# A change to a kernel

A Trainium2 kernel in Tile. Each change is traced through the code before it is run; then its result is given, and at the end why.

## The inputs

From the reference program:

~~~python
D_MODEL = 1024
BATCH = 1
SEQ = 1024
DEPTH = 2
CHUNK = 64
N_A_LAYERS = DEPTH // 2
N_B_LAYERS = DEPTH - N_A_LAYERS
A_HEADS = 8
A_HEAD_K = 128
A_HEAD_V = 128
A_QK_WIDTH = A_HEADS * A_HEAD_K
A_V_WIDTH = A_HEADS * A_HEAD_V
A_CONV = 4
A_CONV_WIDTH = 2 * A_QK_WIDTH + A_V_WIDTH
A_IN_WIDTH = 2 * A_QK_WIDTH + 2 * A_V_WIDTH + 2 * A_HEADS
B_HEADS = 16
B_HEAD_DIM = 64
B_WIDTH = B_HEADS * B_HEAD_DIM
LEFT_CHUNKS = 8
BAND = (LEFT_CHUNKS + 1) * CHUNK
REL_CLIP = 256
FFN_DIM = 2816
FFN_CONV = 3
EPS = 1e-6
NEG_INF = -1e30
kernel_name = "yoco_gdn_chunkattn_convffn"
_drawn_inputs = setup_inputs
def setup_inputs(seed: int = 0) -> dict:
    key = jax.random.key(seed)
    ks = jax.random.split(key, 22)
    def nrm(k, shape, scale):
        return jax.random.normal(k, shape, jnp.float32) * scale
    dt = jnp.exp(jax.random.uniform(ks[5], (N_A_LAYERS, A_HEADS), jnp.float32,
                                    minval=math.log(1e-3), maxval=math.log(1e-1)))
    return {
        "x": nrm(ks[0], (BATCH, SEQ, D_MODEL), 1.0),
        "a_norm": 1.0 + nrm(ks[1], (N_A_LAYERS, D_MODEL), 0.02),
        "a_w_in": nrm(ks[2], (N_A_LAYERS, D_MODEL, A_IN_WIDTH), D_MODEL ** -0.5),
        "a_conv": nrm(ks[3], (N_A_LAYERS, A_CONV, A_CONV_WIDTH), A_CONV ** -0.5),
        "a_A_log": jnp.log(jax.random.uniform(ks[4], (N_A_LAYERS, A_HEADS), jnp.float32, minval=1.0, maxval=16.0)),
        "a_dt_bias": dt + jnp.log(-jnp.expm1(-dt)),
        "a_out_norm": 1.0 + nrm(ks[6], (N_A_LAYERS, A_HEAD_V), 0.02),
        "a_w_out": nrm(ks[7], (N_A_LAYERS, A_V_WIDTH, D_MODEL), A_V_WIDTH ** -0.5),
        "kv_norm": 1.0 + nrm(ks[8], (D_MODEL,), 0.02),
        "w_kv": nrm(ks[9], (D_MODEL, 2 * B_WIDTH), D_MODEL ** -0.5),
        "b_norm": 1.0 + nrm(ks[10], (N_B_LAYERS, D_MODEL), 0.02),
        "b_w_q": nrm(ks[11], (N_B_LAYERS, D_MODEL, B_WIDTH), D_MODEL ** -0.5),
        "b_rel_bias": nrm(ks[12], (N_B_LAYERS, B_HEADS, 2 * REL_CLIP + 1), 0.1),
        "b_w_out": nrm(ks[13], (N_B_LAYERS, B_WIDTH, D_MODEL), B_WIDTH ** -0.5),
        "f_norm": 1.0 + nrm(ks[14], (DEPTH, D_MODEL), 0.02),
        "f_w_up": nrm(ks[15], (DEPTH, D_MODEL, 2 * FFN_DIM), D_MODEL ** -0.5),
        "f_conv": nrm(ks[16], (DEPTH, FFN_CONV, 2 * FFN_DIM), FFN_CONV ** -0.5),
        "f_conv_b": nrm(ks[17], (DEPTH, 2 * FFN_DIM), 0.01),
        "f_w_down": nrm(ks[18], (DEPTH, FFN_DIM, D_MODEL), FFN_DIM ** -0.5),
        "final_norm": 1.0 + nrm(ks[19], (D_MODEL,), 0.02),
    }
def setup_inputs(seed=0):
    import zlib
    import numpy as np
    out = dict(_drawn_inputs(seed))
    spreads = {}
    factors = {'a_out_norm': 4.458,
     'kv_norm': 8.0,
     'b_norm': 8.0,
     'b_rel_bias': 7.741,
     'f_norm': 2.961,
     'f_conv_b': 6.054,
     'final_norm': 2.838}
    for name, (base, spread) in spreads.items():
        noise = np.random.default_rng([zlib.crc32(name.encode()), seed]).standard_normal(out[name].shape)
        drawn = base * np.exp(spread * noise) if base else spread * noise
        out[name] = __import__('jax').numpy.asarray(drawn.astype(out[name].dtype))
    for name, factor in factors.items():
        out[name] = (out[name] * factor).astype(out[name].dtype)
    return out
~~~

## The kernel

This version passes the check below. Parts that the changes do not touch are left out, as marked.

~~~python
from collections import deque
from contextlib import ExitStack
import concourse.bass as bass
import concourse.tile as tile
from concourse import mybir
from concourse.masks import make_identity
from concourse._compat import with_exitstack
F32 = mybir.dt.float32
F32R = mybir.dt.float32r
I32 = mybir.dt.int32
AF = mybir.ActivationFunctionType
ALU = mybir.AluOpType
AX = mybir.AxisListType
P = 128
SEQ = 1024
KT = 8
HALF = 512
NH_A = 8
NH_B = 16
FP = 22
# ... lines 21 to 38 left out
):
    nc = tc.nc
    SB = dict(reuse_waits="tile")
    PS = dict(space=bass.MemoryType.PSUM, reuse_waits="tile")
    const = ctx.enter_context(tc.tile_pool(name="const", bufs=1))
    actp = ctx.enter_context(tc.tile_pool(name="actp", bufs=1))
# ... lines 45 to 69 left out
    epst = const.tile([P, 1], F32, name="epst")
# ... lines 71 to 79 left out
    def split_w(raw, shape, fold=None, on_act=False):
        n = 4 if fold is not None and not on_act else 1
        cut = [slice(i * shape[1] // n, (i + 1) * shape[1] // n) for i in range(n)]
# ... lines 83 to 89 left out
        hi = wp.tile(shape, F32R, name="whi", tag="whi")
        lo = wp.tile(shape, F32R, name="wlo", tag="wlo")
# ... lines 92 to 95 left out
    def load_w(src, c0, k0=0, nk=KT, w=P, fold=None, on_act=False):
# ... lines 97 to 100 left out
    def dense(ps, wt, wcol, rh, rl, ks, s, first=True, last=True):
        hi, lo = wt
# ... lines 103 to 109 left out
    def hs(s):
        return slice(s * HALF, (s + 1) * HALF)
# ... lines 112 to 174 left out
    def dense_gen(load, post):
        wt = load()
        for s in range(2):
            ps = pacc.tile([P, HALF], F32, name="acc", tag="acc", bufs=3)
            for i in range(KT):
                dense(ps, wt, 0, xh, xl, FULL[i : i + 1], s, first=i == 0, last=i == KT - 1)
                yield
            post(s, ps)
    def split_act(dst, src, s, k):
        nc.scalar.copy(dst[0][k][s], src)
        (nc.vector if k % 2 == 0 else nc.gpsimd).tensor_tensor(dst[1][k][s], src, dst[0][k][s].bitcast(F32), op=ALU.subtract)
    rsn = const.tile([P, 2, 8], F32, name="rsn")
    def sum_in_acts(s):
        return actp.tile([P, HALF], F32, name="nacc", tag=f"xl5_{s}")
    env = {"acc": sum_in_acts}
# ... lines 190 to 201 stand in the diff
        rs = rsn[:, s]
        nc.scalar.activation(rs, pss[:, 0:8], AF.Sqrt, scale=1.0 / SEQ, bias=epst)
# ... lines 204 to 220 stand in the diff
        def start():
            act_tiles((0, 1), acts)
            wv.mark("acts")
            for s in range(2):
                for k in range(soon):
                    early(k, s)
            return
            yield
        def go_on():
            begin()
            for k in range(soon, n):
# ... lines 232 to 234 left out
            yield
        def sums(jobs):
            jobs = [(wt, s, h[m][:, hs(s)], alloc(), m) for wt, m, s in jobs]
            begun = False
            for wt, s, hm, ps, m in jobs:
                begun = residual(m, s, hm, ps)
                if begun:
                    yield
            for i in range(n):
                for wt, s, hm, ps, m in jobs:
                    dense(ps, wt, 0, *acts, ks[i : i + 1], s, first=i == 0 and not begun, last=i == n - 1)
                    yield
            for wt, s, hm, ps, m in jobs:
                if begun:
                    nc.vector.tensor_copy(hm, ps)
                else:
                    nc.vector.tensor_tensor(hm, ps, hm, op=ALU.add)
        def first_parts():
            a, b = [load_w(w, m * P, nk=n) for m in range(2)]
            yield from sums([(a, 0, 0), (a, 0, 1), (b, 1, 0)])
            yield from sums([(b, 1, 1)])
        def part(m, halves):
            wt = load_w(w, m * P, nk=n)
            for s in halves:
                yield from sums([(wt, m, s)])
        def rest(s):
            w_ = 1024 // (KT - n)
            it = norm_steps(h, s, g, normed, keep=True)
            for c in range(KT - n):
                wt = load_w(w, c * w_, k0=n, nk=KT - n, w=w_)
                for m in range(c * w_ // P, (c + 1) * w_ // P):
                    ps = alloc()
                    dense(ps, wt, m * P - c * w_, *acts, [(k - n, k) for k in range(n, KT)], s)
                    yield
                    nc.vector.tensor_tensor(h[m][:, hs(s)], ps, h[m][:, hs(s)], op=ALU.add)
                    nc.sync.dma_start(out=d_r[m][:, hs(s)], in_=h[m][:, hs(s)])
                    next(it)
# ... lines 272 to 274 left out
            def go():
                t0 = wv.now
                next(it)
                yield
                wv.late.append((lambda: True, lambda: t0 + 3, it))
# ... lines 280 to 295 left out
    pacc = main_ps.enter_context(tc.tile_pool(name="pacc", bufs=3, **PS))
    pchain = main_ps.enter_context(tc.tile_pool(name="pchain", bufs=2, **PS))
    paux = main_ps.enter_context(tc.tile_pool(name="paux", bufs=3, **PS))
# ... lines 299 to 302 left out
    with ExitStack() as ph:
        wp = ph.enter_context(tc.tile_pool(name="wp0", bufs=2, **SB))
        dp = ph.enter_context(tc.tile_pool(name="dp", bufs=1, **SB))
# ... lines 306 to 311 left out
        dq = early_dp.enter_context(tc.tile_pool(name="dq", bufs=1, side="right", **SB))
# ... lines 313 to 333 left out
        def project(m, dst, key, need=()):
            dd = []
            def post(s, ps):
                if s == 0:
                    dd.append(dst())
                    dd.append(dp.tile([P, 4], F32, name="halo", tag="halo", bufs=2))
# ... lines 340 to 420 left out
        def invert_blocks(g):
            d_m, d_u = d_ms[g], d_us[g]
            B = dq.tile([64, 32, 32], F32, name="B", tag="B", bufs=1)
            tmp = dq.tile([64, 1024], F32, name="Btmp", tag="Btmp", bufs=1)
            nc.sync.dma_start(out=B, in_=d_m.rearrange("a s c b j i -> (a s c b) j i"))
            nc.gpsimd.memset(B.rearrange("p j i -> p (j i)")[:, 0:1024:33], 1.0)
            def column(i):
                t_ = tmp[:, 0 : i * i].rearrange("p (c j) -> p c j", c=i)
# ... lines 429 to 446 left out
        def merge(hd, s):
# ... lines 448 to 459 left out
            X = dp.tile([P, 4, 32], F32, name="X", tag="X", bufs=1)
# ... lines 461 to 571 left out
        def take_x(i):
            if i % 2 == 0:
                t_ = dp.tile([P, 2, SEQ], F32, name="xt", tag="kq", bufs=4)
                x_tiles.extend(t_[:, j] for j in range(2))
            nc.sync.dma_start(out=x_tiles[i], in_=x[i * P : (i + 1) * P, :])
        def norm_x(i):
            t_ = x_tiles[i]
            jk = dq.tile([P, SEQ], F32, name="xj", tag="vT", bufs=2)
# ... lines 580 to 661 left out
                    ps = pacc.tile([P, HALF], F32, name="acc", tag="acc", bufs=3)
# ... lines 663 to 702 left out
        def after(key, n):
            return lambda: wv.at[key] + n
# ... lines 705 to 723 left out
        ring = []
        def spare():
            if not ring:
                for _ in range(2):
                    t_ = dp.tile([P, 2, SEQ], F32, name="spare", tag="kq", bufs=4)
# ... lines 729 to 732 left out
        env["aux"] = lambda name: paux.tile([P, HALF], F32, name=name, tag="pa")
# ... lines 734 to 753 left out
        with tc.manual_schedule(engines={mybir.EngineType.PE}):
# ... lines 755 to 761 left out
            for _ in range((1, 1, 2, 0)[1]):
                gate_z(next(zs))
# ... lines 764 to 766 left out
            for g in range(4):
                if g < 2:
                    queue_kq(g + 2)
                    queue_v(g + 2)
                    for _ in range((1, 1, 2, 0)[2 + g]):
                        gate_z(next(zs))
                if g == 2:
                    for hd in zs:
                        gate_z(hd)
                    acts, normed, tails = queue_out(
                        a_w_out, h, 6, 6, d_r0, add_x, early_yz, wv.has(("chain", 2, 1)), lambda s: wv.has(("act", 6, s), ("act", 7, s)), g_f[:, 0],
                        lambda: pacc.tile([P, HALF], F32, name="acco", tag="acc", bufs=3),
# ... lines 779 to 783 left out
            for g in range(4):
                for s in range(2):
                    wv.until(wv.has(*[(w, hd, s) for w in ("prep", "merged") for hd in pair(g)]), *((2, 1.0, 0.8) if g + s == 0 else (1.4, 1.2, 1.2)))
                    for c in range(4 * s, 4 * s + 4):
                        its = [step(hd, c, st, *parts[hd, s], Us[hd, s]) for hd in pair(g)]
                        while its:
                            for it in list(its):
                                try:
                                    next(it)
                                except StopIteration:
                                    its.remove(it)
# ... lines 795 to 799 left out
    def two_tiles(wts, tail):
        pss = [[pacc.tile([P, HALF], F32, name="acc", tag="u", bufs=4) for _ in range(2)] for _ in wts]
        for s in range(2):
            for n, (ps, wt) in enumerate(zip(pss, wts)):
                for i in range(KT):
                    dense(ps[s], wt, 0, xh, xl, FULL[i : i + 1], s, first=i == 0, last=i == KT - 1)
                    if (n, i) in ((0, 6), (1, 3)):
                        next(tail, None)
            for _ in tail:
                pass
            yield pss
    def ffn(layer, h, hp, xs, tail, d_r, last):
        w_up, w_dn = f_w_up[layer], f_w_down[layer]
        sub, add = ALU.subtract, ALU.add
        tt = lambda eng, o, a, b, op: eng.tensor_tensor(o, a, b, op=op)
# ... lines 815 to 822 stand in the diff
            jobs.setdefault(max(i, 0), []).append((rank, f))
        def cut(src, ring):
            hi, lo = [wf.tile([P, HALF], F32R, name=ring + x, tag=ring + x, bufs=3 if ring == "u" else 2) for x in "hl"]
            nc.scalar.copy(hi, src)
            tt(nc.gpsimd, lo, src, hi.bitcast(F32), sub)
            return hi, lo
        def triple(ps, w, x, cw, first, last):
            mm(ps, w[0][:, cw], x[0], start=first, stop=False, skip_group_check=True)
            mm(ps, w[0][:, cw], x[1], start=False, stop=False, skip_group_check=True)
            mm(ps, w[1][:, cw], x[0], start=False, stop=last, skip_group_check=True)
        kc = [slice(k * P, (k + 1) * P) for k in range(4)]
        lo4, hi4 = range(4), range(4, 8)
        own = lambda ks, s: [(xs[0][k][s], xs[1][k][s]) for k in ks]
# ... lines 836 to 862 stand in the diff
            k0, m = 4 * (q % 10 - 1), j if q < 20 else FP + j
            nc.sync.dma_start(out=t_, in_=w_up[k0 * P : (k0 + 4) * P, m * P : (m + 1) * P].rearrange("(k p) m -> p k m", p=P))
            raw[j, q] = t_.rearrange("p k m -> p (k m)")
        def operand(j, n):
            a = lambda q: raw[j, q]
            if n == 7:
                tt(nc.vector, a(21), a(11), a(21), sub)
            elif n == 6:
                tt(nc.vector, a(21), a(22), a(21), sub)
            elif n == 5:
                tt(nc.vector, a(11), a(21), a(11), add)
            elif n == 3:
                tt(nc.vector, a(12), a(12), a(21), sub)
            ops[j, n] = cut(a({1: 11, 2: 12, 7: 21, 6: 21, 5: 11, 4: 22, 3: 12}[n]), "u")
        pre, conv_t, hid, keep, bank = {}, {}, {}, {}, {}
# ... lines 878 to 881 left out
        def taps(j, v, step, c0=0, c1=SEQ):
            w, m = cf[:, layer, FP * v + j, :], FP * v + j
            if (j, v) not in conv_t:
                conv_t[j, v] = tp.tile([P, SEQ], F32, name=("gate", "val")[v], tag=("gate", "val")[v])
            t_, p_ = conv_t[j, v], pre[j][v]
            if step == 0:
                nc.scalar.activation(t_[:, c0:c1], p_[:, c0:c1], AF.Identity, scale=w[:, 2:3], bias=cfb[:, layer, m : m + 1])
            else:
                a = max(c0, step)
                nc.vector.scalar_tensor_tensor(t_[:, a:c1], p_[:, a - step : c1 - step], w[:, 2 - step : 3 - step], t_[:, a:c1], op0=ALU.mult, op1=ALU.add)
        def silu(j, c0=0, c1=SEQ):
            nc.scalar.activation(conv_t[j, 0][:, c0:c1], conv_t[j, 0][:, c0:c1], AF.Silu)
        def gated(j, c0=0, c1=SEQ):
            tt(nc.vector, conv_t[j, 1][:, c0:c1], conv_t[j, 1][:, c0:c1], conv_t[j, 0][:, c0:c1], ALU.mult)
        def hidden(j, c0=0, c1=SEQ):
            if j not in hid:
                if j == FP - 1:
                    hid[j] = [fin.tile([P, SEQ], F32R, name=f"hid{i}", tag=f"hid{i}") for i in "hl"]
                else:
                    hid[j] = [hp.tile([P, SEQ], F32R, name=f"hid{i}", tag=f"h{layer + 1}_{2 * (j % 3) + n}") for n, i in enumerate("hl")]
            (hh, hl), v_ = hid[j], conv_t[j, 1]
            nc.scalar.copy(hh[:, c0:c1], v_[:, c0:c1])
            tt(nc.vector, hl[:, c0:c1], v_[:, c0:c1], hh[:, c0:c1].bitcast(F32), sub)
        def product(j, n):
# ... lines 906 to 908 left out
            for k in range(4):
                triple(bank[j, o], ops[j, n], X[n][k], kc[k], o == n and k == 0, k == 3)
        def after(j, n):
            p_ = bank[j, {2: 1, 4: 7, 3: 5}.get(n, n)]
            g_, v_ = new_pre(j)
            if n == 1:
                keep[j] = tp.tile([P, HALF], F32, name="keep", tag="keep", bufs=2)
                nc.scalar.copy(keep[j], p_)
            elif n == 6:
                tt(nc.vector, keep[j], p_, keep[j], add)
                keep[j, 7] = tp.tile([P, HALF], F32, name="keep7", tag="keep7")
                tt(nc.vector, keep[j, 7], bank[j, 7], keep[j], add)
            elif n == 5:
                tt(nc.vector, v_[:, HALF:SEQ], p_, keep[j, 7], add)
            elif n == 2:
                nc.scalar.copy(g_[:, 0:HALF], p_)
            elif n == 4:
                tt(nc.vector, v_[:, 0:HALF], p_, keep[j], add)
            elif n == 3:
                tt(nc.vector, g_[:, HALF:SEQ], p_, keep[j], add)
        pos, dpos = {}, {}
        def step(key, f):
            pos[key] = len(seq)
            seq.append(f)
        ops0 = {}
        first_ps = {}
        def plain(i):
            def f():
# ... lines 937 to 957 stand in the diff
                step((j, s + 1), lambda j=j, n=n: product(j, n))
                i = pos[j, s + 1]
                at(i - 2, lambda j=j, n=n: operand(j, n))
                due[i] = (j, n)
# ... lines 962 to 977 stand in the diff
        for q in (11, 12, 21, 22):
            load(0, q)
        for q in (11, 21, 22):
            load(1, q)
        at(0, lambda: [ops0.__setitem__((r, c), cut(raw[0, 10 * (r + 1) + c + 1], "d" if (r, c) == (1, 1) else "u")) for r, c in ((0, 0), (0, 1), (1, 0), (1, 1))], 0)
# ... lines 983 to 1003 stand in the diff
                lambda: (taps(FP - 1, 0, 2, c0, c1), silu(FP - 1, c0, c1), gated(FP - 1, c0, c1), hidden(FP - 1, c0, c1)),
# ... lines 1005 to 1011 stand in the diff
        at(end, half(0, HALF)[0], 2)
        at(end + 1, half(0, HALF)[1], 2)
# ... lines 1014 to 1027 stand in the diff
                nc.sync.dma_start(out=hr, in_=d_r[u])
            else:
                for c in range(2):
# ... lines 1031 to 1037 stand in the diff
                        x_ = [t_[:, hs(s)] for t_ in hid[2 * g + i]]
                        o = i * 256 + (u % 2) * P
                        triple(ps[:, hs(s)], w_, x_, slice(o, o + P), i == 0, i == 1)
                return
            for t in range(4):
                o_ = ps[:, t * 256 : (t + 1) * 256]
                if g == 0:
                    for c in range(2):
                        nc.tensor.matmul(o_[:, c * P : (c + 1) * P], hrs[g, u][:, c * HALF + t * P : c * HALF + (t + 1) * P], ident, is_transpose=True, start=t % 2 == 0 and c == 0, stop=False, skip_group_check=True)
            for t in range(4):
                o_ = ps[:, t * 256 : (t + 1) * 256]
                tk = slice((4 * (u % 2) + t) * P, (4 * (u % 2) + t + 1) * P)
                for i in range(2):
                    hh, hl = [x_[:, tk] for x_ in hid[2 * g + i]]
                    c = slice(i * 256, (i + 1) * 256)
                    mm(o_, hh, w_[0][:, c], start=i == 0 and g > 0, stop=False, skip_group_check=True)
                    mm(o_, hh, w_[1][:, c], start=False, stop=False, skip_group_check=True)
                    mm(o_, hl, w_[0][:, c], start=False, stop=i == 1, skip_group_check=True)
        def down_sum(g, u):
            hr = hrs[g, u]
            if g == 0 and layer == 1:
                nc.scalar.copy(hr, dps[g, u])
            else:
# ... lines 1061 to 1074 stand in the diff
            t_ = wf.tile([P, nk, w], F32, name="fr", tag=next(raws), bufs=2)
            nc.sync.dma_start(out=t_, in_=w_dn[k0 * P : (k0 + nk) * P, c0 : c0 + w].rearrange("(k p) m -> p k m", p=P))
            fw[key] = t_.rearrange("p k m -> p (k m)")
        k0 = 2 * NG
        fh, fps, norms = {}, {}, []
        n0 = len(seq)
        if layer == 0:
            order = [(0, m) for m in range(KT)] + [(1, m) for m in range(KT)]
            ring = lambda s, m: "d" if s == 0 and m in (3, 4) else "u"
            halves = {}
            def part(s, m, ks):
                def f():
                    if ks[0] == 0:
                        if s == 0 and m in (3, 4):
                            if not halves:
                                halves[0] = pacc.tile([P, SEQ], F32, name="pf", tag="d", bufs=2)
                            fps[s, m] = halves[0][:, hs(m - 3)]
                        else:
                            fps[s, m] = pacc.tile([P, HALF], F32, name="pf", tag="u", bufs=4)
                    for k in ks:
                        triple(fps[s, m], fw[s, m], [t_[:, hs(s)] for t_ in hid[k0 + k]], kc[k], k == 0, k == 3)
                return f
            def closing(s, m):
                def f():
                    tt(nc.vector, fh[m][:, hs(s)], fps[s, m], fh[m][:, hs(s)], add)
                    if m == 0:
                        norms.append(norm_steps(fh, s, None, last))
                    next(norms[s])
                    nc.sync.dma_start(out=d_h[m][:, hs(s)], in_=fh[m][:, hs(s)])
                    if s == 1:
                        for _ in range(1 if m < 2 else 2):
                            next(norms[0], None)
                return f
            for m in range(5):
                step(("f", 0, m, 0), part(0, m, range(3)))
            for m in range(5):
                step(("f", 0, m), part(0, m, range(3, 4)))
            for s, m in order[5:]:
# ... lines 1113 to 1120 stand in the diff
                    fh[m] = fin.tile([P, SEQ], F32, name=f"h{m}", tag=f"h{m}")
# ... lines 1122 to 1139 stand in the diff
                def f():
                    ps = fps[t] = pacc.tile([P, SEQ], F32, name="pf", tag="d", bufs=2)
                    for c in range(2):
                        for k in range(2):
                            hh, hl = [x_[:, t * P : (t + 1) * P] for x_ in hid[k0 + k]]
                            hi, lo = fw[k, c]
                            mm(ps[:, hs(c)], hh, hi, start=k == 0, stop=False)
# ... lines 1147 to 1165 stand in the diff
                for _, f in sorted(jobs.pop(i, ()), key=lambda j_: j_[0]):
                    f()
                if i < len(seq):
                    seq[i]()
        assert not jobs
        left.close()
        return right, norms[1] if norms else None
    main_ps.close()
    main_ps = ctx.enter_context(ExitStack())
    pacc = main_ps.enter_context(tc.tile_pool(name="pacc1", bufs=1, **PS))
    env["aux"] = lambda name: pacc.tile([P, SEQ], F32, name=name, tag="d", bufs=2)
    d_h = [dram.tile([P, SEQ], F32, name=f"d_h{k}") for k in range(KT)]
    xb = ([[None, None] for _ in range(KT)], [[None, None] for _ in range(KT)])
    ctx_f, tail0 = ffn(0, h, hp, normed, tails[0], d_r0, xb)
    ctx_o = ctx.enter_context(ExitStack())
    wp = ctx_o.enter_context(tc.tile_pool(name="wp1", bufs=2, **SB))
    xh, xl = xb
    first = two_tiles([load_w(w_kv, 0, fold=g_kv, on_act=True), load_w(b_w_q, 0, fold=g_b, on_act=True)], tail0)
    next(first)
    ctx_f.close()
    ctx_h.close()
    d_o = [dram.tile([P, SEQ], F32, name=f"d_o{k}") for k in range(KT)]
    with ExitStack() as ph:
        odd = ctx_o.enter_context(tc.tile_pool(name="bp1", bufs=1, **SB))
        bp = ph.enter_context(tc.tile_pool(name="bp", bufs=1, **SB))
        early_bp = ExitStack()
        even = early_bp.enter_context(tc.tile_pool(name="bp0", bufs=1, side="right", **SB))
# ... lines 1193 to 1200 left out
        def queue_kv(p):
            own = [(slice(64 * a, 64 * a + 64), slice(64 - 64 * a, 128 - 64 * a)) for a in range(2)]
            kv = kvs[p] = {}
            def post_k(s, ps):
                if s == 0:
                    kv["k"] = [(odd if p % 2 else even).tile([P, SEQ], F32R, name="kA", tag="kA", bufs=2) for _ in range(2)]
                c, kA = hs(s), kv["k"]
                for a, (r, r2) in enumerate(own):
                    nc.scalar.copy(kA[a][r, c], ps[r])
                    nc.vector.tensor_tensor(kA[a][r2, c], ps[r], kA[a][r, c].bitcast(F32), op=ALU.subtract)
            def post_q(s, ps):
                if s == 0:
                    kv["q"] = [(odd if p % 2 else even).tile([P, SEQ], F32R, name="qA", tag="qA", bufs=2) for _ in range(2)]
                    kv["ql"] = q_low(p % 2)
                c, qA, qL = hs(s), kv["q"], kv["ql"]
                for a, (r, r2) in enumerate(own):
                    nc.scalar.activation(qA[a][r, c], ps[r], AF.Copy, scale=0.125)
# ... lines 1218 to 1221 left out
            def turn(s, vt):
# ... lines 1223 to 1225 left out
                for a in range(2):
                    vs = kv["v"][a][:, 4 * s : 4 * s + 4, :]
                    src = pv[:, :, 64 * a : 64 * a + 64]
# ... lines 1229 to 1248 left out
        def bias_tile(hd):
            b = bp.tile([P, 640], F32, name="bt", tag="bt", bufs=3)
            src = bass.AP(b_bias.tensor, b_bias.offset + hd * 767, [[1, P], [1, 640]])
# ... lines 1252 to 1255 left out
        def scores(a, t, kA, qA, qL, bt):
# ... lines 1257 to 1261 left out
            k0 = (t - nk + 1) * P
# ... lines 1263 to 1275 left out
        def attend(a, tp, kv, sc, oT, more, tail):
# ... lines 1277 to 1324 left out
            for b0 in range(0, len(blocks), 2):
                bl = blocks[b0 : b0 + 2]
                p_ = turn(bl)
# ... lines 1328 to 1331 left out
                tail = lambda b0=b0, bl=bl, p_=p_: apply(b0, bl, *p_)
            last = tail
            def end():
# ... lines 1335 to 1337 left out
        def units():
            for p in range(8):
                oT = (odd if p % 2 else even).tile([P, SEQ], F32, name="oT", tag="oT", bufs=1)
                bts = [bias_tile(2 * p)]
                for a, tp in [(i % 2, i // 2) if p == 7 else (i // 4, i % 4) for i in range(8)]:
                    if a == len(bts):
                        bts.append(bias_tile(2 * p + 1))
                    yield p, a, tp, oT, bts[a]
        def score_steps(u, sc):
            p, a, tp, _, bt = u
# ... lines 1348 to 1355 left out
        env["aux"] = lambda name: pB.tile([P, HALF], F32, name=name, tag="pt", bufs=2)
# ... lines 1357 to 1371 left out
        def last_act(oT, s):
# ... lines 1373 to 1375 left out
            yield
        wv = Weave()
        queue_kv(0)
        main_ps.close()
        pB = ph.enter_context(tc.tile_pool(name="pB", bufs=1, **PS))
        pacc = ph.enter_context(tc.tile_pool(name="paccB", bufs=1, **PS))
        with tc.manual_schedule(engines={mybir.EngineType.PE}):
            for p in range(1, 8):
                queue_kv(p)
            acts, normed, tails = queue_out(
                b_w_out, h, 7, 6, d_r1, add_h, early_o, wv.has(("o", 5)), lambda s: wv.has(("act", s)), g_f[:, 1],
                lambda: pacc.tile([P, HALF], F32, name="acco", tag="acc", bufs=3),
                begin, wv.has(("o", 6)), 4, 3)
            ahead = deque()
            us = units()
            def look():
                u = next(us, None)
                if u is not None:
                    sc = []
                    ahead.append((u, sc))
                    return score_steps(u, sc)
                return iter(())
            for _ in range(2):
                for _ in look():
                    wv.fill(2)
            tail = None
            while ahead:
                (p, a, tp, oT, _), sc = ahead.popleft()
# ... lines 1404 to 1406 left out
                def more():
                    i = next(hook)
                    if i < 6 and (1, 0, 1, 0, 0, 0)[i]:
                        next(steps, None)
                    wv.fill((1.8, 1, 2, 1.7, 2.2, 1)[min(i, 5)])
                tail = attend(a, tp, kvs[p], sc, oT, more, tail)
                def close(tail=tail, p=p, a=a, tp=tp, oT=oT):
                    tail()
                    if p == 7 and a == 1 and tp % 2 == 1:
                        wv.late.append((wv.has("acts"), lambda: 0, last_act(oT, tp // 2)))
                    if p < 7 and (a, tp) == (1, 3):
                        nc.sync.dma_start(out=d_o[p], in_=oT)
                        wv.mark(("o", p))
                tail = close
                for _ in steps:
                    more()
            tail()
            wv.until(lambda: not (wv.dense or wv.short or wv.late), 3)
    ctx_o.close()
    pacc = ctx.enter_context(tc.tile_pool(name="pacc2", bufs=1, **PS))
# ... lines 1427 to 1442 stand in the diff
def _lay(i):
    import numpy as np
    def colv(a, n):
        return np.asarray(a).reshape(n, P).T
    c = [
        np.asarray(i["a_conv"])[0].reshape(4, 24, P).transpose(2, 1, 0).reshape(P, -1),
        np.asarray(i["f_conv"]).reshape(2, 3, 44, P).transpose(3, 0, 2, 1).reshape(P, -1),
        np.asarray(i["f_conv_b"]).reshape(2, 44, P).transpose(2, 0, 1).reshape(P, -1),
        colv(i["a_norm"], 8),
        colv(i["f_norm"], 16),
# ... lines 1453 to 1459 left out
    bias = np.pad(rb, ((0, 0), (0, 639 - 256)), mode="edge")[:, 256 - 127 :]
    d = {
# ... lines 1462 to 1469 left out
        "b_bias": bias,
# ... lines 1471 to 1474 left out
def kernel(**inputs):
# ... lines 1476 to 1483 left out
    for name, a in laid.items():
        arrays[f"in_{name}_dram"] = a
        args.append(nc.dram_tensor(f"in_{name}_dram", a.shape, _mybir.dt.from_np(a.dtype), kind="ExternalInput").ap())
# ... lines 1487 to 1491 left out
~~~

## The check

Each version is built for the chip and then run in the instruction-level simulator with its race detector on. The run must end, and the outputs must be finite and agree with the reference within bounds. A version can fail by a data race, a semaphore race, a deadlock, NaN or inf, wrong values, a read of memory that it has not written, or a refusal by the build. The simulator fills memory that was never written with NaN and refuses most reads of bytes that still belong to an earlier tile. Tile gives a tile its slot at its first write; tiles of one tag take their slots in the order in which the code first writes them, while other ready work may be reordered; a deadlock over slots is found when the kernel is built.

## Change 1, to the kernel above

~~~diff
--- before.py
+++ after.py
@@ -190,12 +190,15 @@
     hp = wp = None
     def norm_steps(h, s, g, dst, keep=False):
         acc = env["acc"](s)
+        before = None
         for k in range(KT):
             sq = acc if k == 0 else env["tmp"]()
             nc.scalar.activation(sq, h[k][:, hs(s)], AF.Square)
-            if k > 0:
-                nc.vector.tensor_tensor(acc, acc, sq, op=ALU.add)
-            yield
+            if before is not None:
+                nc.vector.tensor_tensor(acc, acc, before, op=ALU.add)
+            before = sq if k > 0 else None
+            yield
+        nc.vector.tensor_tensor(acc, acc, before, op=ALU.add)
         pss = env["aux"]("pss")
         for t in range(4):
             mm(pss[:, 2 * t : 2 * t + 2], acc[:, t * P : (t + 1) * P], ones[:, 0:2], start=True, stop=True)
@@ -204,17 +207,25 @@
         nc.vector.reciprocal(rs, rs)
         yield
         act_tiles((s,), dst)
+        def low(t_, k):
+            eng = (nc.gpsimd if k < 4 else nc.vector) if keep and s == 1 else (nc.vector if k % 2 == 0 else nc.gpsimd)
+            eng.tensor_tensor(dst[1][k][s], t_, dst[0][k][s].bitcast(F32), op=ALU.subtract)
         psb = env["aux"]("psb")
         for t in range(4):
             mm(psb[:, t * P : (t + 1) * P], rs[:, 2 * t : 2 * t + 1].broadcast_to([P, P]), ident, start=True, stop=True)
+        before = None
         for k in range(KT):
             t_ = h[k][:, hs(s)] if keep else env["tmp"]()
             if g is None:
                 nc.vector.tensor_tensor(t_, psb[:, 0:HALF], h[k][:, hs(s)], op=ALU.mult)
             else:
                 nc.vector.scalar_tensor_tensor(t_, h[k][:, hs(s)], g[:, k : k + 1], psb[:, 0:HALF], op0=ALU.mult, op1=ALU.mult)
-            split_act(dst, t_, s, k)
-            yield
+            nc.scalar.copy(dst[0][k][s], t_)
+            if before is not None:
+                low(*before)
+            before = t_, k
+            yield
+        low(*before)
     wv = None
     def queue_out(w, h, n, soon, d_r, residual, early, start_need, late_need, g, alloc, begin, begin_need, both, delay):
         ks = FULL[:n]
@@ -815,8 +826,9 @@
         d_hu = [dram.tile([P, SEQ], F32, name=f"d_hu{layer}_{u}") for u in range(KT)]
         left, right = ExitStack(), ExitStack()
         tp = left.enter_context(tc.tile_pool(name=f"ft{layer}", bufs=1, **SB))
-        wf = left.enter_context(tc.tile_pool(name=f"fw{layer}", bufs=1, **SB))
-        xt = right.enter_context(tc.tile_pool(name=f"xt{layer}", bufs=1, side="right", **SB))
+        wf = right.enter_context(tc.tile_pool(name=f"fw{layer}", bufs=1, side="right", **SB))
+        ctx_x = ExitStack()
+        xt = ctx_x.enter_context(tc.tile_pool(name=f"xt{layer}", bufs=1, **SB))
         NG = 9 if layer == 0 else 10
         seq, jobs = [], {}
         def at(i, f, rank=1):
@@ -836,27 +848,38 @@
         more = lambda n: [tuple(xt.tile([P, HALF], F32R, name=f"x{n}{i}{k}", tag=f"x{n}{i}{k}") for i in "hl") for k in range(4)]
         X = {1: own(lo4, 0), 2: own(hi4, 0)}
         b = lambda k, s: h[k][:, hs(s)]
-        def split(n, k, src):
-            d = X[n][k]
-            nc.scalar.copy(d[0], src)
-            tt(nc.vector if k % 2 else nc.gpsimd, d[1], src, d[0].bitcast(F32), sub)
-        def sums32():
+        def high(n, k, src):
+            nc.scalar.copy(X[n][k][0], src)
+        def low(n, k, src, eng):
+            tt(eng, X[n][k][1], src, X[n][k][0].bitcast(F32), sub)
+        def sums3():
             for k in range(4):
                 tt(nc.vector, b(k, 1), b(4 + k, 1), b(k, 1), sub)
+        def sums2():
+            for k in range(4):
                 tt(nc.vector, b(k, 0), b(k, 1), b(k, 0), add)
-                split(6, k, b(k, 0))
-        def sums3():
+                high(6, k, b(k, 0))
+        def lows2():
             for k in range(4):
-                X[7].append(tuple(actp.tile([P, HALF], F32R, name=f"x7{i}{k}", tag=f"x{i}{k}_1") for i in "hl"))
-                split(7, k, b(k, 1))
-        def sums41():
+                low(6, k, b(k, 0), nc.vector)
+        def parts3():
+            X[7] = [tuple(actp.tile([P, HALF], F32R, name=f"x7{i}{k}", tag=f"x{i}{k}_1") for i in "hl") for k in range(4)]
+            for k in range(4):
+                high(7, k, b(k, 1))
+            for k in range(4):
+                low(7, k, b(k, 1), nc.vector if k % 2 else nc.gpsimd)
+        def sums1():
+            for k in range(4):
+                tt(nc.vector, b(4 + k, 1), b(4 + k, 1), b(k, 0), sub)
+                high(5, k, b(4 + k, 1))
+            for k in range(4):
+                low(5, k, b(4 + k, 1), nc.vector)
+        def sums4():
             for k in range(4):
                 tt(nc.vector, b(4 + k, 0), b(4 + k, 0), b(k, 0), sub)
-                tt(nc.vector, b(k, 0), b(4 + k, 1), b(k, 0), sub)
-                split(5, k, b(k, 0))
-        def sums4():
+                high(4, k, b(4 + k, 0))
             for k in range(4):
-                split(4, k, b(4 + k, 0))
+                low(4, k, b(4 + k, 0), nc.gpsimd if k % 2 else nc.vector)
         raw, ops = {}, {}
         def load(j, q):
             t_ = wf.tile([P, 4, P], F32, name=f"r{q}", tag=f"r{q}", bufs=1 if q == 12 else 2)
@@ -937,21 +960,20 @@
                 s, r, c = ((0, 0, 0), (0, 0, 1), (0, 1, 0), (0, 1, 1), (1, 0, 0), (1, 1, 0), (1, 0, 1), (1, 1, 1))[i]
                 if c == 0:
                     first_ps[s, r] = pacc.tile([P, HALF], F32, name="pu0", tag="u", bufs=4)
-                if i == 3:
-                    next(tail)
                 if i == 4:
-                    for _ in tail:
-                        pass
-                    X[7], X[3] = [], own(hi4, 1)
+                    X[3] = own(hi4, 1)
                 x_ = own((lo4, hi4)[c], s)
                 for k in range(4):
                     triple(first_ps[s, r], ops0[r, c], x_[k], kc[k], c == 0 and k == 0, c == 1 and k == 3)
-                    if i == 1 and k == 2:
+                    if (i, k) == (0, 3):
                         next(tail)
+                    if (i, k) == (1, 1):
+                        for _ in tail:
+                            pass
             return f
         for i in range(8):
             step((0, i), plain(i))
-        spread = lambda n, lo: [lo + (i * n) // 8 for i in range(8)]
+        units = lambda g: (0, 2, 4, 6, 1, 3, 5, 7) if g == 9 else range(KT)
         due = {}
         for j in range(1, FP):
             for s, n in enumerate((1, 7, 2, 6, 5, 4, 3) if j == 1 else (1, 7, 6, 5, 2, 4, 3)):
@@ -962,16 +984,16 @@
                 t_ = 7 * j + s
                 for g in range(NG):
                     t0 = 7 * (2 * g + 2) + 6
-                    offs = [0, 2, 3, 5, 6, 8, 9, 11] if g < 9 else [1, 3, 5]
-                    for u, o in enumerate(offs):
+                    offs = [0, 2, 3, 5, 6, 8, 9, 11] if g < 9 else [0, 2, 3, 5, 6]
+                    for u, o in zip(units(g), offs):
                         if t_ == t0 + o and j < FP:
                             step(("d", g, u), lambda g=g, u=u: down(g, u))
         for g in range(NG):
-            for u in range(KT):
+            for u in units(g):
                 if ("d", g, u) not in pos:
                     step(("d", g, u), lambda g=g, u=u: down(g, u))
         for i, (j, n) in due.items():
-            at(i + 1, lambda j=j, n=n: after(j, n), 0)
+            at(i + 1 if (j, n) != (1, 2) else i + 4, lambda j=j, n=n: after(j, n), 0)
         end = pos[FP - 1, 7]
         def nx(j, s):
             return pos[j + 1, s] if j + 1 < FP else end + s
@@ -983,21 +1005,23 @@
         for i, (s, r) in ((2, (0, 0)), (4, (0, 1)), (7, (1, 0)), (8, (1, 1))):
             at(i, lambda s=s, r=r: nc.scalar.copy(new_pre(0)[r][:, hs(s)], first_ps[s, r]), 0)
         X[6], X[5], X[4] = more("t2"), more("t1"), more("t4")
-        at(5, sums32, 0)
-        at(6, sums3, 0)
-        at(7, sums41, 0)
+        at(2, sums3, 1)
+        at(3, sums2, 1)
+        at(4, lows2, 1)
+        at(6, parts3, 2)
+        at(7, sums1, 2)
         at(8, sums4, 2)
         at(5, lambda: load(1, 12), 3)
         for j in range(1, FP - 1):
             for q, s in ((21, 2), (11, 3), (22, 4), (12, 7)):
                 at(pos[j, s], lambda j=j, q=q: load(j + 1, q), 3)
         for j in range(FP - 1):
-            at(pos[j, 7] if j else 9, lambda j=j: (taps(j, 1, 0), taps(j, 1, 1)), 2)
-            at(nx(j, 1) if j else 9, lambda j=j: (taps(j, 1, 2), taps(j, 0, 0)), 2)
-            at(nx(j, 2) if j else 10, lambda j=j: taps(j, 0, 1), 2)
-            at(nx(j, 3) if j else 11, lambda j=j: (taps(j, 0, 2), silu(j)), 2)
-            at(nx(j, 4), lambda j=j: gated(j), 2)
-            at(nx(j, 5), lambda j=j: hidden(j), 2)
+            at(pos[j, 7] if j else 10, lambda j=j: (taps(j, 1, 0), taps(j, 1, 1)), 2)
+            at(nx(j, 1) if j else 11, lambda j=j: (taps(j, 1, 2), taps(j, 0, 0)), 2)
+            at(nx(j, 2) if j else 11, lambda j=j: taps(j, 0, 1), 2)
+            at(nx(j, 3) if j else 12, lambda j=j: (taps(j, 0, 2), silu(j)), 2)
+            at(nx(j, 4) if j else 13, lambda j=j: gated(j), 2)
+            at(nx(j, 5) if j else 13, lambda j=j: hidden(j), 2)
         def half(c0, c1):
             return (
                 lambda: (taps(FP - 1, 1, 0, c0, c1), taps(FP - 1, 1, 1, c0, c1), taps(FP - 1, 1, 2, c0, c1), taps(FP - 1, 0, 0, c0, c1), taps(FP - 1, 0, 1, c0, c1)),
@@ -1005,7 +1029,7 @@
             )
         def open_fin():
             nonlocal fin
-            right.close()
+            ctx_x.close()
             fin = right.enter_context(tc.tile_pool(name=f"fin{layer}", bufs=1, side="right", **SB))
         fin = None
         at(end + 1, open_fin, 0)
@@ -1014,14 +1038,17 @@
         at(end + 2, lambda: (half(HALF, SEQ)[0](), half(HALF, SEQ)[1]()), 2)
         dops, hrs, dps, draw = {}, {}, {}, {}
         turns = iter(range(999))
-        def new_hr():
+        def new_hr(held):
+            if held:
+                return fin.tile([P, SEQ], F32, name="hr", tag="hr", bufs=3)
             return hp.tile([P, SEQ], F32, name="hr", tag=f"h{layer + 1}_{6 + next(turns) % 2}")
-        def load_dn(g, p_):
+        def load_dn(g, u):
+            p_ = u // 2
             t_ = wf.tile([P, 2, 256], F32, name="dr", tag="dr", bufs=2)
             nc.sync.dma_start(out=t_, in_=w_dn[2 * g * P : (2 * g + 2) * P, p_ * 256 : (p_ + 1) * 256].rearrange("(k p) m -> p k m", p=P))
-            draw[g, p_] = t_.rearrange("p k m -> p (k m)")
+            draw[g, u] = t_.rearrange("p k m -> p (k m)")
         def load_h(g, u):
-            hr = hrs[g, u] = new_hr()
+            hr = hrs[g, u] = new_hr(g == 9 and u in (3, 5, 7))
             if g > 0:
                 nc.sync.dma_start(out=hr, in_=d_hu[u])
             elif layer == 0:
@@ -1031,7 +1058,7 @@
                     nc.sync.dma_start(out=hr[:, hs(c)], in_=d_r[u // 2 * 2 + c][:, hs(u % 2)])
         def down(g, u):
             ps = dps[g, u] = pacc.tile([P, SEQ], F32, name="pd", tag="d", bufs=2)
-            w_ = dops[g, u // 2]
+            w_ = dops[g, u]
             if layer == 0:
                 for s in range(2):
                     for i in range(2):
@@ -1061,14 +1088,18 @@
                 tt(nc.vector, hr, dps[g, u], hr, add)
             nc.sync.dma_start(out=d_hu[u], in_=hr)
         for g in range(NG):
-            for u in range(KT):
+            prev = None
+            for u in units(g):
                 i = pos["d", g, u]
-                if u % 2 == 0:
-                    at(i - 5, lambda g=g, u=u: load_dn(g, u // 2), 3)
-                    at(i - 2, lambda g=g, u=u: dops.__setitem__((g, u // 2), cut(draw[g, u // 2], "d")), 1)
-                prev = pos["d", g, u - 1] + 1 if u else i - 3
-                at(prev, lambda g=g, u=u: load_h(g, u), 4)
+                if prev is None or prev // 2 != u // 2:
+                    at(i - 5, lambda g=g, u=u: load_dn(g, u), 3)
+                    at(i - 1 if g == 9 else i - 2, lambda g=g, u=u: dops.__setitem__((g, u), cut(draw[g, u], "d")), -1 if g == 9 else 1)
+                else:
+                    at(i, lambda g=g, u=u, prev=prev: dops.__setitem__((g, u), dops[g, prev]), 1)
+                t_ = pos["d", g, prev] + 1 if prev is not None else i - 3
+                at(end + 1 if g == 9 and u in (3, 5, 7) else t_, lambda g=g, u=u: load_h(g, u), 4)
                 at(i + 1, lambda g=g, u=u: down_sum(g, u), 0)
+                prev = u
         raws = iter([f"r{q}" for q in (11, 21, 22)] * 99)
         fw = {}
         def load_last(key, k0, nk, c0, w):
@@ -1113,8 +1144,8 @@
                 step(("f", s, m), part(s, m, range(4)))
             for n, (s, m) in enumerate(order):
                 i = pos.get(("f", s, m, 0), pos["f", s, m])
-                at(n0 - 3 + n if n < 5 else i - 5, lambda s=s, m=m: load_last((s, m, "r"), k0, 4, m * P, P), 3)
-                at(i - 2, lambda s=s, m=m: fw.__setitem__((s, m), cut(fw[s, m, "r"], ring(s, m))))
+                at((n0 - 4, n0 - 3, n0 - 2, n0 - 5, n0 - 5)[n] if n < 5 else i - 5, lambda s=s, m=m: load_last((s, m, "r"), k0, 4, m * P, P), 3)
+                at(end - 1 if ring(s, m) == "d" else i - 2, lambda s=s, m=m: fw.__setitem__((s, m), cut(fw[s, m, "r"], ring(s, m))), -1)
                 at(pos["f", s, m] + 1, closing(s, m), 0)
             def fin_h():
                 for m in range(KT):
@@ -1122,18 +1153,23 @@
                 for s in range(2):
                     for m in range(KT):
                         nc.sync.dma_start(out=fh[m][:, hs(s)], in_=d_hu[m][:, hs(s)])
-                env["tmp"] = lambda: fin.tile([P, HALF], F32, name="nt", tag="nt", bufs=3)
+                rooms = [(fin, "nt", 2), (wf, "dr", 2), (wf, "r12", 1), (fin, "nt", 2), (wf, "dr", 2)]
+                def tmp():
+                    rooms.append(rooms.pop(0))
+                    pool, tag, n = rooms[-1]
+                    return pool.tile([P, HALF], F32, name="nt", tag=tag, bufs=n)
+                env["tmp"] = tmp
                 env["acc"] = lambda s: fin.tile([P, HALF], F32, name="nacc", tag="nacc")
                 env["aux"] = lambda name: pacc.tile([P, SEQ], F32, name=name, tag="d", bufs=2)
             at(end + 1, fin_h, 3)
         else:
             def prep_last(k, c):
-                hi, lo = [fin.tile([P, HALF], F32R, name=f"f{x}", tag=f"f{x}{k}{c}") for x in "hl"]
+                hi, lo = [actp.tile([P, HALF], F32R, name=f"f{x}{k}{c}", tag=f"x{x}{2 * k + c}_0") for x in "hl"]
                 nc.scalar.copy(hi, fw[k, c])
                 tt(nc.gpsimd, lo, fw[k, c], hi.bitcast(F32), sub)
                 fw[k, c] = hi, lo
             def load_t(t):
-                fh[t] = fin.tile([P, SEQ], F32, name="ht", tag="ht", bufs=3)
+                fh[t] = fin.tile([P, SEQ], F32, name="ht", tag="ht", bufs=4)
                 for p_ in range(4):
                     nc.sync.dma_start(out=fh[t][:, p_ * 256 : (p_ + 1) * 256], in_=d_hu[2 * p_ + t // 4][:, t % 4 * 256 : (t % 4 + 1) * 256])
             def tile_of(t):
@@ -1147,19 +1183,26 @@
                             mm(ps[:, hs(c)], hh, lo, start=False, stop=False)
                             mm(ps[:, hs(c)], hl, hi, start=False, stop=k == 1)
                 return f
+            its = {}
             def closing(t):
                 def f():
                     for c in range(2):
                         tt(nc.vector, fh[t][:, hs(c)], fps[t][:, hs(c)], fh[t][:, hs(c)], add)
-                    last(t, fh[t], fin)
+                    its[t] = last(t, fh[t], fin)
+                    next(its[t])
+                    if t > 0:
+                        next(its[t - 1], None)
+                    if t == KT - 1:
+                        next(its[t], None)
                 return f
             for t in range(KT):
                 step(("f", t), tile_of(t))
             for n, (k, c) in enumerate(((0, 0), (1, 0), (0, 1), (1, 1))):
-                at(end - 1 + n, lambda k=k, c=c: load_last((k, c), k0 + k, 1, c * HALF, HALF), 3)
-                at(end + 3 + n // 2, lambda k=k, c=c: prep_last(k, c))
+                at(end - 2 + n, lambda k=k, c=c: load_last((k, c), k0 + k, 1, c * HALF, HALF), 3)
+                at(end + 1 + n, lambda k=k, c=c: prep_last(k, c), -1)
+            at(end + 1, lambda: last(None, None, fin), 3)
             for t in range(KT):
-                at(pos["f", t] - 2 if t > 1 else n0 - 1, lambda t=t: load_t(t), 4)
+                at(max(pos["f", t] - 3, n0) if t > 3 else n0 - 2, lambda t=t: load_t(t), 4)
                 at(pos["f", t] + 1, closing(t), 0)
         with tc.manual_schedule():
             for i in range(len(seq) + 8):
@@ -1427,16 +1470,20 @@
     env["aux"] = lambda name: pacc.tile([P, SEQ], F32, name=name, tag="d", bufs=2)
     g_fin = []
     def norm_out(t, ht, fin):
-        if not g_fin:
+        if t is None:
             g_fin.append(fin.tile([P, SEQ], F32, name="g_fin", tag="g_fin"))
             nc.sync.dma_start(out=g_fin[0], in_=rows[:, 16:].broadcast_to([P, SEQ]))
-        ss = fin.tile([P, 2], F32, name="ss", tag="ss", bufs=2)
-        nc.scalar.activation(fin.tile([P, SEQ], F32, name="jk", tag="jk"), ht, AF.Square, accum_out=ss[:, 0:1])
-        nc.scalar.activation(ss[:, 1:2], ss[:, 0:1], AF.Sqrt, scale=1.0 / SEQ, bias=epst)
-        nc.vector.reciprocal(ss[:, 1:2], ss[:, 1:2])
-        for i in range(2):
-            nc.vector.scalar_tensor_tensor(ht[:, hs(i)], ht[:, hs(i)], ss[:, 1:2], g_fin[0][:, hs(i)], op0=ALU.mult, op1=ALU.mult)
-            nc.sync.dma_start(out=out[t * P : (t + 1) * P, hs(i)], in_=ht[:, hs(i)])
+            return
+        def go():
+            ss = fin.tile([P, 2], F32, name="ss", tag="ss", bufs=3)
+            nc.scalar.activation(fin.tile([P, SEQ], F32, name="jk", tag="jk"), ht, AF.Square, accum_out=ss[:, 0:1])
+            nc.scalar.activation(ss[:, 1:2], ss[:, 0:1], AF.Sqrt, scale=1.0 / SEQ, bias=epst)
+            yield
+            nc.vector.reciprocal(ss[:, 1:2], ss[:, 1:2])
+            for i in range(2):
+                nc.vector.scalar_tensor_tensor(ht[:, hs(i)], ht[:, hs(i)], ss[:, 1:2], g_fin[0][:, hs(i)], op0=ALU.mult, op1=ALU.mult)
+                nc.sync.dma_start(out=out[t * P : (t + 1) * P, hs(i)], in_=ht[:, hs(i)])
+        return go()
     ctx_f, _ = ffn(1, h, hp, normed, tails[0], d_r1, norm_out)
     ctx_f.close()
     ctx_h.close()
~~~

### Trace

1. The diff in order.
- `norm_steps`: each square is added one trip late, so `before` lives across a `yield`; the low halves also lag one trip, through `low`.
- `ffn` pools: `wf` goes to the right side, and `xt` goes to the left under `ctx_x`.
- `split`/`sums*` become `high`, `low`, `sums3`, `sums2`, `lows2`, `parts3`, `sums1`, `sums4`.
- `plain`: the tail is drained during step 1.
- `units(9)` order and `offs` change, and `after(1, 2)` moves to `i + 4`.
- Jobs for the sums and the j = 0 taps move.
- `open_fin` closes `ctx_x`. `new_hr(held)` uses `fin` tag `hr`, 3 slots.
- `load_dn`, `dops` and `load_h` are keyed by u, with new times.
- Layer 0 closing: load and cut times, and `rooms` for `tmp`.
- Layer 1 closing: `prep_last` uses `actp`; `ht` goes from 3 to 4 slots; `load_t` moves; `last` is a generator split over two closings.
- `norm_out`: a first call with `t is None`, then `go()`.

2. Are the new sums the same algebra? `sums3` leaves b(k,1) = h(4+k,1) − h(k,1). `sums2` adds that to b(k,0) for X[6]. The old code then formed b(4+k,0) − b(k,0) for X[4] and b(4+k,1) − b(k,0) for X[5], both with this b(k,0). `sums1` now writes X[5]'s difference to b(4+k,1), leaving b(k,0) intact for `sums4`. The values agree. `sums3` runs at job 2, after the tail drained in step 1 has written the high half of h.

3. `parts3` takes tags `x{i}{k}_1` at job 6. Does a later `plain` still read the old tiles? In (s, r, c), half 1 with c = 0 occurs at i = 4 and 5; i = 6 and 7 have c = 1 and read `hi4`. The old `lo4` readers precede job 6, so this closes.

4. Does `after(1, 2)` at i + 4 hold a bank too long? For j = 1 the products stand at 8 to 14 in order 1, 7, 2, 6, 5, 4, 3. n = 2 is at 10, so its copy is at 14. The next product wanting a new bank, j = 2 n = 1, is at 15; the gate taps start there too, behind the copy. It closes.

5. In `norm_steps`, the eighth `next` in `rest` now leaves the last square unread; the add comes with the ninth. For `tails[0]` that ninth appears to fall inside `ffn`, after `ph` and its pools close. `acc` lives in `actp`, but where `env["tmp"]` allocates for that norm is on left-out lines, as are the lines after `next(it)`. The suspicion stays open and cannot carry the verdict.

6. Layer 1, g = 9: which steps are its units? t0 = 7·20 + 6 = 146. Offsets 0, 2, 3, 5, 6 place u = 0, 2, 4, 6, 1 after products 146, 148, 149, 151, 152. Counting from d0 = 0: d2 3, d4 5, d6 8, d1 10, `end` 11, d3 12, d5 13, d7 14, so n0 = 15 = end + 4.

7. `load_dn` has two `dr` slots and runs at i − 5; cuts run at i − 1 with rank −1. The load for d5 is at 8 and needs the cut of d1 at 9; the load for d7 is at 9 and needs the cut of d3 at 11. Does the blocked sync queue hold back something those cuts need? The cuts are on ScalarE and GpSimd, and their `d` slots come free after down d4 (5) and down d6 (8). `load_h(9, 1)` sits behind the d7 load, but its reader `down_sum` is at 11 with rank 0, behind the cut of rank −1. No cycle here.

8. Does `load_t` read `d_hu` after it is stored? t = 0 to 3 read u = 0, 2, 4, 6; the last of these is stored by `down_sum` at 9, and these loads are at n0 − 2 = 13. t ≥ 4 reads u = 1, 3, 5, 7; the last store is at 15 and the loads start at 16. Writers come first.

9. The `ht` ring: four slots, t = 0 to 3 filled at 13. For t = 4, `at(max(pos["f", t] - 3, n0) if t > 3 else n0 - 2, ...)` gives max(19 − 3, 15) = 16, rank 4. Its first write goes to the slot of `fh[0]`. When is the last access to `fh[0]`?
- `closing(0)` runs at pos f0 + 1 = 16, rank 0: the adds, then `its[0] = last(...)` and `next(its[0])`. That trip stops at the `yield` after the Square and Sqrt.
- The scaling of `ht` and `nc.sync.dma_start(out=out[...], in_=ht[:, hs(i)])` come only from `next(its[t - 1], None)` in `closing(1)`, at 17.
So the load into that slot is written at 16 and the store that frees it at 17.

10. Could the two pass each other? Both are `nc.sync.dma_start`. The block is `with tc.manual_schedule():`, with no `engines` given, where other blocks restrict it to PE, so sync instructions appear to keep the written order. The Trainium skill's DMA page says a semaphore wait for a DMA happens on the issuing sequencer before dispatch, so sync stands at the t = 4 load until `fh[0]` is free. Freeing it needs the two output stores of t = 0, which stand behind that load on the same sequencer. Unlike step 7, waiter and releaser share one queue: a cycle.

11. Was this closed earlier? Before, three slots and pos − 2 put t = 3 at n0 + 1, rank 4, while `closing(0)` at n0 + 1, rank 0, already issued the stores. The generator moves the stores one step later, and the extra slot is spent by moving the load one step earlier per tile. A middle trip: t = 5 loads at 17, `fh[1]` is stored at 18. The last: t = 7 loads at 19, `fh[3]` is stored at 20. Each is one step short.

12. Other places, briefly. `g_fin` is loaded at end + 1, behind `open_fin` of rank 0. `ss` has three slots for at most two live tiles. `prep_last` uses half-0 tags of `actp`, indices 0 to 3, whose last products are done by `end`. `hr` in `fin` is requested at end + 1, rank 4, after the pool opens. None opens a fault.

13. Forecast: the square held across the pool's closing is only possible, since its allocation is not printed. The `ht` cycle follows from printed positions and holds on every schedule keeping the sync order: the load for t = 4 waits on stores queued behind it. The build's slot check is expected to report a deadlock.

Verdict before the run: it deadlocks (chance of passing: 9 in 100).

### Result

The version deadlocked.

~~~text
DeadlockException: Deadlock detected!
Tile ht_25289 (needed by I-25290, InstDMACopy from kernel.py::1174) is waiting for a slot of tag 'ht' (without tag= or offset=, a tile's tag is its name) of pool 'fin1' (bufs=4); all of that tag's slots are held by ht_25188, ht_25193, ht_25198, ht_25203.
Tile pf_25429 (needed by I-25430, InstMatmult from kernel.py::1182) is waiting for a slot of tag 'd' of pool 'pacc2' (bufs=2); all of that tag's slots are held by pf_25381, pf_25405.
If the tiles on a line above must be live at the same time, raise bufs= for their tag or give some of them another tag.
  line 1535, in kernel: with _tile.TileContext(nc) as tc:
~~~

## Trying a fix

Steps 9 to 11 found this. Tile `ht_25289` is the load of t = 4 and the four named holders are t = 0 to 3. The second line likely follows: `pf_25429` waits because `closing(4)`, which would free `pf_25381`, needs the blocked load.

~~~diff
--- before.py
+++ after.py
@@ -1203,5 +1203,5 @@
             at(end + 1, lambda: last(None, None, fin), 3)
             for t in range(KT):
-                at(max(pos["f", t] - 3, n0) if t > 3 else n0 - 2, lambda t=t: load_t(t), 4)
+                at(pos["f", t] - 2 if t > 3 else n0 - 2, lambda t=t: load_t(t), 4)
                 at(pos["f", t] + 1, closing(t), 0)
         with tc.manual_schedule():
~~~

Loads of t = 4 to 7 now stand at 17 to 20 with rank 4, behind `closing(1)` to `closing(4)` of rank 0, which issue the stores of `fh[0]` to `fh[3]`. Four slots suffice and the pool does not grow. Each load still precedes its closing, the first at 20. The message names no other stuck tag. The remaining risk is step 5's open suspicion, a last square read after its pool closes, which the build stop could have hidden. Chance of passing: 80 in 100.

The patched version passed the check.

The run confirms that the load one step later cures the fault, and that step 5's held square passes the check; the patched version was not run on a chip. It gives up the earlier load for t = 4 to 7 and keeps the fourth slot and the generator. "The message names no other stuck tag" is false: it also names tag `d`. A fifth `ht` slot would be another place, untested.

## Why change 1 failed

A load that reuses a slot has to be written after the last store from that slot when both stand on one ordered queue. The rule comes from the written order of the jobs under `tc.manual_schedule()`, and the build's message bears it out. Before the change, `closing` issued its stores in its own step at rank 0, ahead of the load of rank 4.

On a chip. The build stops while the instructions are being ordered, so no program exists and nothing reaches a chip.

The trace in hindsight. The forecast was right, and step 9 decided it; step 10 completed the cycle. Its "appear to keep the written order" was an inference about `tc.manual_schedule()`, which the message and the run bear out. The later trips in step 11 also recount. Step 5 rested on left-out lines, as it said; the patched version keeps that `norm_steps` unchanged and passed the check. The trace did not foresee that `pf` tiles would also be left waiting.

To carry over. When a change splits a tile's closing work over a `yield`, or moves ring loads earlier, recount, for each reused slot, the job and rank of the new load against those of the last store of the old tile. If both sit on one manually ordered queue, the store must be written first.
